# Handoff of the three short-convolution results (q, k, v) from the Vector engine to the Scalar engine's SiLU

A Trainium2 kernel in raw Bass, reviewed for correctness before it was run.

## The reference

~~~python
import jax, jax.numpy as jnp
from jax import lax
import numpy as np
D_MODEL = 1024
BATCH = 1
SEQ = 512
DEPTH = 1
MEM_LEN = 256
MIX_W = D_MODEL // 2
N_BRANCH = 4
CONV_W = MIX_W
CONV_K = 31
DN_HEADS = 4
DN_HEAD_DIM = MIX_W // DN_HEADS
DN_CONV_K = 4
DN_CHUNK = 64
GM_W = MIX_W
GM_GROUPS = 4
GM_CHUNK = 128
POOL_W = MIX_W
POOL_WINDOWS = (2, 4, 8, 16)
POOL_GROUPS = len(POOL_WINDOWS)
XA_HEADS = 4
XA_HEAD_DIM = D_MODEL // XA_HEADS
FFN_W = 4 * D_MODEL
IN_W = 2 * CONV_W + 4 * MIX_W + 2 * DN_HEADS + 2 * GM_W + POOL_W + N_BRANCH * D_MODEL
kernel_name = 'hybrid_gated_conv_deltanet_gmlp_pool_trunk'
def rmsnorm(x, g, eps=1e-6):
    xf = x.astype(jnp.float32)
    y = xf * lax.rsqrt(jnp.mean(xf * xf, axis=-1, keepdims=True) + eps)
    return (y * g.astype(jnp.float32)).astype(x.dtype)
def layernorm(x, g, b, eps=1e-5):
    xf = x.astype(jnp.float32)
    mu = jnp.mean(xf, axis=-1, keepdims=True)
    var = jnp.mean(jnp.square(xf - mu), axis=-1, keepdims=True)
    y = (xf - mu) * lax.rsqrt(var + eps)
    return (y * g.astype(jnp.float32) + b.astype(jnp.float32)).astype(x.dtype)
def causal_dwconv(x, w):
    K, C = w.shape
    return lax.conv_general_dilated(x, w[:, None, :].astype(x.dtype), window_strides=(1,),
                                    padding=[(K - 1, 0)],
                                    dimension_numbers=('NWC', 'WIO', 'NWC'),
                                    feature_group_count=C)
def gated_delta_rule(q, k, v, g, beta):
    B, S, H, Dk = q.shape
    Dv = v.shape[-1]
    C = DN_CHUNK
    N = S // C
    f32 = jnp.float32
    q = q.astype(f32)
    k = k.astype(f32)
    q = q * lax.rsqrt(jnp.sum(q * q, -1, keepdims=True) + 1e-6) * (Dk ** -0.5)
    k = k * lax.rsqrt(jnp.sum(k * k, -1, keepdims=True) + 1e-6)
    def chunks(t):
        t = t.astype(f32).reshape((B, N, C, H) + t.shape[3:])
        return jnp.moveaxis(t, 3, 2)
    q, k, v, g, beta = chunks(q), chunks(k), chunks(v), chunks(g), chunks(beta)
    gam = jnp.cumsum(g, axis=-1)
    causal = jnp.tril(jnp.ones((C, C), bool))
    strict = jnp.tril(jnp.ones((C, C), bool), -1)
    decay = jnp.exp(jnp.where(causal, gam[..., :, None] - gam[..., None, :], -jnp.inf))
    kb = k * beta[..., None]
    a = jnp.where(strict, jnp.einsum('bnhid,bnhjd->bnhij', kb, k) * decay, 0.0)
    rhs = jnp.concatenate([v * beta[..., None], kb * jnp.exp(gam)[..., None]], axis=-1)
    sol = lax.linalg.triangular_solve(a + jnp.eye(C, dtype=f32), rhs, left_side=True,
                                      lower=True, unit_diagonal=True)
    u, w = sol[..., :Dv], sol[..., Dv:]
    attn = jnp.einsum('bnhid,bnhjd->bnhij', q, k) * decay
    q_dec = q * jnp.exp(gam)[..., None]
    g_last = gam[..., -1]
    k_dec = k * jnp.exp(g_last[..., None] - gam)[..., None]
    def step(state, xs):
        u_n, w_n, attn_n, qd_n, kd_n, gl_n = xs
        v_new = u_n - jnp.einsum('bhck,bhkv->bhcv', w_n, state)
        o_n = (jnp.einsum('bhck,bhkv->bhcv', qd_n, state)
               + jnp.einsum('bhij,bhjv->bhiv', attn_n, v_new))
        state = (state * jnp.exp(gl_n)[..., None, None]
                 + jnp.einsum('bhck,bhcv->bhkv', kd_n, v_new))
        return state, o_n
    xs = tuple(jnp.moveaxis(t, 1, 0) for t in (u, w, attn, q_dec, k_dec, g_last))
    state0 = jnp.zeros((B, H, Dk, Dv), f32)
    _, o = lax.scan(step, state0, xs)
    return jnp.transpose(o, (1, 0, 3, 2, 4)).reshape(B, S, H, Dv)
def multiscale_pool(x):
    B, S, C = x.shape
    Cg = C // POOL_GROUPS
    xf = x.astype(jnp.float32).reshape(B, S, POOL_GROUPS, Cg)
    cs = jnp.cumsum(xf, axis=1)
    cs_pad = jnp.concatenate([jnp.zeros((B, 1, POOL_GROUPS, Cg), jnp.float32), cs], axis=1)
    t = jnp.arange(S)
    outs = []
    for gi, win in enumerate(POOL_WINDOWS):
        upper = cs[:, :, gi]
        lower = jnp.concatenate([jnp.zeros((B, win - 1, Cg), jnp.float32),
                                 cs_pad[:, :S - win + 1, gi]], axis=1)
        count = jnp.minimum(t + 1, win).astype(jnp.float32)[None, :, None]
        outs.append((upper - lower) / count)
    return (jnp.stack(outs, axis=2) - xf).astype(x.dtype)
def hybrid_mixer(h, w_in, conv_a_w, conv_a_b, ln_a_g, ln_a_b, dn_conv_w, dn_a_log, dn_dt_bias,
                 dn_norm_g, gm_ln_g, gm_ln_b, gm_ws, gm_bs, pool_w, pool_scale, w_branch, w_out):
    B, S, _ = h.shape
    f32 = jnp.float32
    z = h @ w_in
    sizes = [2 * CONV_W, MIX_W, MIX_W, MIX_W, MIX_W, DN_HEADS, DN_HEADS, 2 * GM_W, POOL_W,
             N_BRANCH * D_MODEL]
    idx = np.cumsum(sizes)[:-1].tolist()
    a_in, dq, dk, dv, dgate, dbeta, da, gm_in, pool_in, gate_in = jnp.split(z, idx, axis=-1)
    a1, a2 = jnp.split(a_in, 2, axis=-1)
    a = a1 * jax.nn.sigmoid(a2)
    a = causal_dwconv(a, conv_a_w) + conv_a_b
    a = jax.nn.silu(layernorm(a, ln_a_g, ln_a_b))
    qkv = jax.nn.silu(causal_dwconv(jnp.concatenate([dq, dk, dv], axis=-1), dn_conv_w))
    q, k, v = jnp.split(qkv, 3, axis=-1)
    heads = lambda t: t.reshape(B, S, DN_HEADS, DN_HEAD_DIM)
    beta = jax.nn.sigmoid(dbeta.astype(f32))
    g = -jnp.exp(dn_a_log.astype(f32)) * jax.nn.softplus(da.astype(f32) + dn_dt_bias.astype(f32))
    o = gated_delta_rule(heads(q), heads(k), heads(v), g, beta)
    o = rmsnorm(o, dn_norm_g) * jax.nn.silu(heads(dgate).astype(f32))
    o = o.reshape(B, S, MIX_W).astype(h.dtype)
    u, vg = jnp.split(jax.nn.gelu(gm_in, approximate=False), 2, axis=-1)
    vg = layernorm(vg, gm_ln_g, gm_ln_b)
    vc = vg.reshape(B, S // GM_CHUNK, GM_CHUNK, GM_GROUPS, GM_W // GM_GROUPS)
    ws = gm_ws * jnp.tril(jnp.ones((GM_CHUNK, GM_CHUNK), gm_ws.dtype))
    mixed = jnp.einsum('gts,bnsgc->bntgc', ws, vc) + gm_bs.T[:, :, None]
    c = u * mixed.reshape(B, S, GM_W)
    p = multiscale_pool(pool_in)
    p = jnp.einsum('bsgc,gcd->bsgd', p, pool_w).reshape(B, S, POOL_W) * pool_scale
    gates = jax.nn.sigmoid(gate_in).reshape(B, S, N_BRANCH, D_MODEL)
    br = jnp.stack([a, o, c, p], axis=2)
    proj = jnp.einsum('bsnc,ncd->bsnd', br, w_branch)
    merged = jnp.sum(gates * proj, axis=2)
    return merged @ w_out
def memory_cross_attention(h, mem, norm_mem, wq, wkv, wo):
    B, S, _ = h.shape
    M = mem.shape[1]
    m = rmsnorm(mem, norm_mem)
    q = (h @ wq).reshape(B, S, XA_HEADS, XA_HEAD_DIM)
    k, v = jnp.split(m @ wkv, 2, axis=-1)
    k = k.reshape(B, M, XA_HEADS, XA_HEAD_DIM)
    v = v.reshape(B, M, XA_HEADS, XA_HEAD_DIM)
    s = jnp.einsum('bshd,bmhd->bhsm', q, k).astype(jnp.float32) * (XA_HEAD_DIM ** -0.5)
    pr = jax.nn.softmax(s, axis=-1).astype(v.dtype)
    o = jnp.einsum('bhsm,bmhd->bshd', pr, v).reshape(B, S, D_MODEL)
    return o @ wo
def squared_relu_mlp(h, w1, w2):
    return jnp.square(jax.nn.relu(h @ w1)) @ w2
def setup_inputs(seed: int = 0) -> dict:
    key = jax.random.key(seed)
    ks = jax.random.split(key, 40)
    f32 = jnp.float32
    L, D = DEPTH, D_MODEL
    nrm = lambda i, shape, scale: jax.random.normal(ks[i], shape, f32) * scale
    gain = lambda i, shape: 1.0 + 0.1 * jax.random.normal(ks[i], shape, f32)
    dt = jnp.exp(jax.random.uniform(ks[10], (L, DN_HEADS), f32) * (np.log(0.1) - np.log(0.001))
                 + np.log(0.001))
    return {
        'x': nrm(0, (BATCH, SEQ, D), 1.0),
        'mem': nrm(1, (BATCH, MEM_LEN, D), 1.0),
        'norm_mix': gain(2, (L, D)),
        'w_in': nrm(3, (L, D, IN_W), D ** -0.5),
        'conv_a_w': nrm(4, (L, CONV_K, CONV_W), CONV_K ** -0.5),
        'conv_a_b': nrm(5, (L, CONV_W), 0.02),
        'ln_a_g': gain(6, (L, CONV_W)),
        'ln_a_b': nrm(7, (L, CONV_W), 0.02),
        'dn_conv_w': nrm(8, (L, DN_CONV_K, 3 * MIX_W), DN_CONV_K ** -0.5),
        'dn_a_log': jnp.log(jax.random.uniform(ks[9], (L, DN_HEADS), f32, 1.0, 16.0)),
        'dn_dt_bias': dt + jnp.log(-jnp.expm1(-dt)),
        'dn_norm_g': gain(11, (L, DN_HEAD_DIM)),
        'gm_ln_g': gain(12, (L, GM_W)),
        'gm_ln_b': nrm(13, (L, GM_W), 0.02),
        'gm_ws': nrm(14, (L, GM_GROUPS, GM_CHUNK, GM_CHUNK), GM_CHUNK ** -0.5),
        'gm_bs': gain(15, (L, GM_GROUPS, GM_CHUNK)),
        'pool_w': nrm(16, (L, POOL_GROUPS, POOL_W // POOL_GROUPS, POOL_W // POOL_GROUPS),
                      (POOL_W // POOL_GROUPS) ** -0.5),
        'pool_scale': gain(17, (L, POOL_W)),
        'w_branch': nrm(18, (L, N_BRANCH, MIX_W, D), MIX_W ** -0.5),
        'w_out': nrm(19, (L, D, D), D ** -0.5),
        'norm_xa': gain(20, (L, D)),
        'norm_mem': gain(21, (L, D)),
        'xa_wq': nrm(22, (L, D, D), D ** -0.5),
        'xa_wkv': nrm(23, (L, D, 2 * D), D ** -0.5),
        'xa_wo': nrm(24, (L, D, D), D ** -0.5),
        'norm_mlp': gain(25, (L, D)),
        'mlp_w1': nrm(26, (L, D, FFN_W), D ** -0.5),
        'mlp_w2': nrm(27, (L, FFN_W, D), FFN_W ** -0.5),
        'norm_f': gain(28, (D,)),
    }
def reference(x, mem, norm_mix, w_in, conv_a_w, conv_a_b, ln_a_g, ln_a_b, dn_conv_w, dn_a_log,
              dn_dt_bias, dn_norm_g, gm_ln_g, gm_ln_b, gm_ws, gm_bs, pool_w, pool_scale, w_branch,
              w_out, norm_xa, norm_mem, xa_wq, xa_wkv, xa_wo, norm_mlp, mlp_w1, mlp_w2, norm_f):
    for l in range(DEPTH):
        x = x + hybrid_mixer(rmsnorm(x, norm_mix[l]), w_in[l], conv_a_w[l], conv_a_b[l], ln_a_g[l],
                             ln_a_b[l], dn_conv_w[l], dn_a_log[l], dn_dt_bias[l], dn_norm_g[l],
                             gm_ln_g[l], gm_ln_b[l], gm_ws[l], gm_bs[l], pool_w[l], pool_scale[l],
                             w_branch[l], w_out[l])
        x = x + memory_cross_attention(rmsnorm(x, norm_xa[l]), mem, norm_mem[l], xa_wq[l],
                                       xa_wkv[l], xa_wo[l])
        x = x + squared_relu_mlp(rmsnorm(x, norm_mlp[l]), mlp_w1[l], mlp_w2[l])
    return rmsnorm(x, norm_f)
_drawn_inputs = setup_inputs
def setup_inputs(seed=0):
    import zlib
    import numpy as np
    out = dict(_drawn_inputs(seed))
    spreads = {}
    factors = {'conv_a_b': 4.802,
     'ln_a_b': 8.0,
     'gm_ln_g': 2.718,
     'gm_ln_b': 8.0,
     'norm_xa': 6.385,
     'norm_mem': 4.121}
    for name, (base, spread) in spreads.items():
        noise = np.random.default_rng([zlib.crc32(name.encode()), seed]).standard_normal(out[name].shape)
        drawn = base * np.exp(spread * noise) if base else spread * noise
        out[name] = __import__('jax').numpy.asarray(drawn.astype(out[name].dtype))
    for name, factor in factors.items():
        out[name] = (out[name] * factor).astype(out[name].dtype)
    return out
~~~

## The kernel before

This version failed with a semaphore race:

~~~text
SemaphoreRace: Activation (I-3957) waits for semaphore $154 conv_q >= 1, which can be met by DVE (I-5543) (incremented it to 1) and also by DVE (I-5544) (incremented it to 3): on hardware the wait may pass after either.
~~~

Parts that the change does not touch are left out, as marked.

~~~python
from contextlib import ExitStack
import numpy as np
import concourse.bass as bass
from concourse import mybir
P = 128
D = 1024
T = 512
MEM = 256
KT = D // P
NT = T // P
MIX = D // 2
MT = MIX // P
HEADS = 4
CK = 31
PADC = 32
FFN = 4 * D
RING = 3
F32 = mybir.dt.float32
F32R = mybir.dt.float32r
ACT = mybir.ActivationFunctionType
ALU = mybir.AluOpType
X = mybir.AxisListType.X
PHASES = [("conv", 8), ("pool", 4), ("gm", 8), ("qkv", 12), ("merge_p", 12), ("merge_c", 12),
          ("dgate", 4), ("merge_o", 12), ("merge_a", 12), ("out", 8), ("kv", 16), ("q", 8),
          ("wo", 8), ("w1", 32), ("w2", 32)]
CONV_LATE = 24
FIRST = {}
NU = 0
# ... lines 29 to 31 left out
TAKE = {"dgate": 0, "out": 4, "kv": 12, "q": 28, "wo": 36, "w1": 44}
COLS = {}
# ... lines 34 to 39 left out
NCOLS = _at
CONST = {}
# ... lines 42 to 46 left out
NCONST = _at
# ... lines 48 to 71 left out
def trunk(nc, wall, x_t, mem_t, w_bd, cols_d, rows_d, gains_d, ws_t, pool_w, const_d, norm_f, out):
    with ExitStack() as ctx:
        def sb(name, shape, dt=F32):
            return ctx.enter_context(nc.sbuf_tensor(name, shape, dt))
        def sem(name):
            return ctx.enter_context(nc.semaphore(name))
# ... lines 78 to 100 left out
        ps = ctx.enter_context(nc.psum_tensor("ps", [P, 8, T], F32))
# ... lines 102 to 141 left out
        names = ("const_in params_in h_low_even h_low_odd x_col x_root x_inv x_rows y_mm x2_in mem_in "
                 "early_in f_in out_sent sq_ready sq_added sum_ready std_ready h_ready h_hi bd_hi bd_split "
                 "bd_ready bd_exp bd_act gelu_ready pooled pool_mm pool_scaled p_hi p_split vt_ready "
                 "vn_std vn_ready mix_ready c_ready c_hi c_split conv_q silu_ready sig2_ready qkv_t "
                 "qkv_tok qk_sq qk_std qk_norm qk_back qk_feat gamrow gb_ready gam_ready egr_ready dec_pre "
                 "dec_exp attn_mm a_mm x0_ready y0_mm lv_t lv_masked lv_p lv_y lv_x lv_xt v_tok o_sum "
# ... lines 148 to 182 left out
        def _(pe):
            def three(dst, st_hi, st_lo, mv_hi, mv_lo, first, last):
                nc.tensor.matmul(dst, st_hi, mv_hi, start=first, stop=False, skip_group_check=True)
                nc.tensor.matmul(dst, st_hi, mv_lo, start=False, stop=False, skip_group_check=True)
                return nc.tensor.matmul(dst, st_lo, mv_hi, start=False, stop=last, skip_group_check=True)
            def unit(slot, bank, ready, n=T, hi=ahi, lo=alo):
                fhi = hi[:, :, :].rearrange("p a c -> p (a c)")
# ... lines 190 to 209 left out
            def merge(name, n, ready):
                first = FIRST[name]
                with pe.Fori(0, 4) as i:
# ... lines 213 to 226 left out
                    last.then_inc(unit_done, 1)
            def mean_square(src, n, ready, tell):
                pe.wait_ge(ready, 1)
                nc.tensor.matmul(ps[:, 7, 0:n], ones, src, start=True, stop=True).then_inc(tell, 1)
            pe.wait_ge(s["const_in"], 16)
            pe.wait_ge(s["sum_ready"], 1)
# ... lines 233 to 280 left out
            pe.wait_ge(s["dec_pre"], 4)
            for n, src in enumerate((4, 2, 3)):
                for h in range(HEADS):
                    if n:
                        pe.wait_ge(s["v_tok"] if n == 1 else s["qkv_tok"], h + 1)
                    for c in range(NT):
                        last = nc.tensor.transpose(ps[:, 4 + h, c * P:(c + 1) * P],
                                                   tiles(src)[:, h, c * P:(c + 1) * P], ident)
                    last.then_inc(s["qkv_t"], 1)
            merge("merge_c", 1, s["c_split"])
# ... lines 291 to 481 left out
                for half in range(2):
                    last = three(ps[:, 2 * t + half, :], ahi[:, slot, t * P:(t + 1) * P],
                                 alo[:, slot, t * P:(t + 1) * P], whi[:, slot, half * T:(half + 1) * T],
                                 wlo[:, slot, half * T:(half + 1) * T], start, stop)
                return last
            def w2_unit(k, slot, start):
                pe.wait_ge(lo_ready, k + FIRST["w2"] + 1)
                pe.wait_ge(s["h1_split"], k + 1)
                for t in range(NT):
                    last = w2_product(slot, t, start, False)
                last.then_inc(unit_done, 1)
            w2 = FIRST["w2"]
            w2_unit(0, w2 % RING, True)
            for k, slot, _ in units(pe, w2 + 1, 28):
                w2_unit(k + 1, slot, False)
            pe.wait_ge(lo_ready, NU)
            pe.wait_ge(s["h1_split"], 32)
            for t in range(NT):
                for k in range(29, 32):
                    last = w2_product((w2 + k) % RING, t, False, k == 31)
                last.then_inc(s["y_mm"], 1)
        @block.scalar
        def _(act):
            steps = Steps(act, act_step)
            act.sem_inc(z_free, 3)
            act.sem_inc(gate_free, 2)
            act.dma_start(const[:, :], const_d).then_inc(s["const_in"], 16)
            act.dma_start(cols[:, :], cols_d).then_inc(s["params_in"], 16)
            act.dma_start(rows[:, :], rows_d.partition_broadcast(P)).then_inc(s["params_in"], 16)
            act.dma_start(wbd[:, :], w_bd).then_inc(s["params_in"], 16)
            act.dma_start(gains, gains_d.partition_broadcast(P)).then_inc(s["early_in"], 16)
            act.dma_start(ws, ws_t).then_inc(s["early_in"], 16)
            act.dma_start(pw, pool_w).then_inc(s["early_in"], 16)
            def high(slot, turn):
                act.wait_ge(raw_in[slot], (turn + 1) * 16)
                nc.scalar.activation(whi[:, slot, :], raw[:, slot, :], ACT.Copy).then_inc(hi_ready, 1)
            def feed(first, k, slot, turn):
                act.wait_ge(unit_done, k + first + 1)
                high(slot, turn + 1)
            def feed_units(first, count):
                for k, slot, turn in units(act, first, count):
                    feed(first, k, slot, turn)
            def z_units(first, count, dst):
                for k, slot, turn in units(act, first, count):
                    act.wait_ge(unit_done, k + first + 1)
                    nc.scalar.activation(zflat[:, bass.ds((k + dst) * T, T)], ps[:, slot, :],
                                         ACT.Copy).then_inc(z_free, 1)
                    high(slot, turn + 1)
            def merge(name, n):
                first = FIRST[name]
                with act.Fori(0, 4) as i:
                    for j in range(RING):
                        slot, turn = (first + j) % RING, i + (first + j) // RING
                        act.wait_ge(unit_done, i * 3 + first + j + 1)
                        if j < 2:
                            act.wait_ge(merged, i * 2 + 8 * n + 2)
                            nc.scalar.activation(sig[:, j, :], ps[:, j, :], ACT.Sigmoid).then_inc(gate_free, 1)
                        high(slot, turn + 1)
            def split_high(dst, src, tell, scale=1.0):
                nc.scalar.activation(dst, src, ACT.Copy, scale=scale).then_inc(tell, 1)
            for k in range(KT):
                act.wait_ge(x_in[k // 2], 16)
                if k >= 2:
                    act.wait_ge(s["sq_added"], k - 1)
                nc.scalar.activation(sq3[:, k % 2, :], xin[:, k, :], ACT.Square).then_inc(s["sq_ready"], 1)
            act.wait_ge(s["params_in"], 48)
            act.wait_ge(s["x_col"], 1)
            nc.scalar.activation(r_ln[:, 0:4], ps[:, 7, 0:4], ACT.Sqrt, bias=col("eps6"), scale=1.0 / D).then_inc(s["x_root"], 1)
            high(0, 0)
            for k in range(KT):
                act.wait_ge(s["h_hi"], k + 1)
                split_high(ahi[:, k, :], xin[:, k, :], s["h_ready"])
            nc.scalar.activation(bdhi[:, :], wbd[:, :], ACT.Copy).then_inc(s["bd_hi"], 1)
            for u in range(1, RING):
                high(u, 0)
            z_units(0, 8, 24)
            act.wait_ge(z_free, 3 + 8)
            nc.scalar.activation(buf[:, 6, :], buf[:, 6, :], ACT.Sigmoid).then_inc(s["sig2_ready"], 1)
            act.wait_ge(s["bd_exp"], 1)
            nc.scalar.activation(s5, s6, ACT.Exp, scale=-1.0).then_inc(s["bd_act"], 1)
            nc.scalar.activation(rows[:, 0:4], rows[:, 0:4], ACT.Exp).then_inc(s["bd_act"], 1)
            act.wait_ge(s["bd_exp"], 2)
            nc.scalar.activation(s6, s5, ACT.Ln).then_inc(s["bd_act"], 1)
            act.wait_ge(s["bd_ready"], 1)
            nc.scalar.activation(beta, ps[:, 4, 0:32].rearrange("p (t e) -> p e t", e=8)[:, 0:4, :],
                                 ACT.Sigmoid).then_inc(s["bd_act"], 1)
            z_units(8, 12, 0)
            act.wait_ge(z_free, 3 + 20)
            for n in (1, 0):
                nc.scalar.activation(buf[:, 1 + n, :], buf[:, 1 + n, :], ACT.Gelu).then_inc(s["gelu_ready"], 1)
            act.wait_ge(s["pool_mm"], 4)
            for g in range(4):
                nc.scalar.activation(z[:, g, :], ps[:, 4 + g, :], ACT.Copy, scale=col("pool_s", g)).then_inc(s["pool_scaled"], 1)
            act.wait_ge(s["pool_scaled"], 4)
            for g in range(4):
                split_high(bhi[:, g, :], z[:, g, :], s["p_hi"])
            z_units(20, 4, 12)
            act.wait_ge(s["vn_var"], 1)
            nc.scalar.activation(r_ln[:, 0:4], r_ln[:, 0:4], ACT.Sqrt, bias=col("eps5")).then_inc(s["vn_std"], 1)
            z_units(24, 8, 16)
            for n in range(3):
                act.wait_ge(s["conv_q"], n + 1)
                nc.scalar.activation(buf[:, 2 + n, :], buf[:, 2 + n, :], ACT.Silu).then_inc(s["silu_ready"], 1)
            act.wait_ge(s["c_ready"], 8)
            for h in range(HEADS):
                act.wait_ge(s["gamrow"], h + 2)
                nc.scalar.activation(tiles(6)[:, h, :], ps[:, 4 + h, :], ACT.Exp).then_inc(s["egr_ready"], 1)
            act.wait_ge(s["decay_ready"], 1)
            nc.scalar.activation(kbe_s, gam, ACT.Exp).then_inc(s["bd_act"], 1)
            nc.scalar.activation(kd_s, kd_s, ACT.Exp).then_inc(s["bd_act"], 1)
            nc.scalar.activation(egl, egl, ACT.Exp).then_inc(s["bd_act"], 1)
            for h in range(HEADS):
                nc.scalar.activation(tiles(0)[:, h, :], tiles(0)[:, h, :], ACT.Exp, scale=-1.0).then_inc(s["dec_exp"], 1)
            for h in range(HEADS):
                nc.scalar.activation(tiles(5)[:, h, :], tiles(5)[:, h, :], ACT.Exp).then_inc(s["dec_exp"], 1)
            merge("merge_p", 0)
            act.wait_ge(unit_done, FIRST["merge_c"])
            for g in range(4):
                split_high(bhi[:, g, :], tiles(1)[:, g, :], s["c_hi"])
            for n in range(2):
                for h in range(HEADS):
                    act.wait_ge(s["qkv_t"], 4 * n + h + 5)
                    if n == 0:
                        act.wait_ge(s["c_split"], 4)
                    else:
                        act.wait_ge(s["qkv_t"], 8)
                    nc.scalar.activation(tiles(1 + n)[:, h, :], ps[:, 4 + h, :], ACT.Copy).then_inc(s["qkv_tok"], 1)
            for n in range(2):
                act.wait_ge(s["qkv_tok"], 4 * n + 4)
                act.wait_ge(s["qkv_t"], 12)
                nc.scalar.activation(buf[:, 3 + n, :], buf[:, 1 + n, :], ACT.Square).then_inc(s["qk_sq"], 1)
            for n in range(2):
                act.wait_ge(s["qk_std"], n + 1)
                nc.scalar.activation((s7, s8)[n], (s7, s8)[n], ACT.Sqrt).then_inc(s["std_ready"], 1)
            merge("merge_c", 1)
            for n in range(2):
                for h in range(HEADS):
                    act.wait_ge(s["qk_back"], 4 * n + h + 1)
                    nc.scalar.activation(tiles(3 + n)[:, h, :], ps[:, h, :], ACT.Copy).then_inc(s["qk_feat"], 1)
            with act.Fori(0, 5) as lv:
                for h in range(HEADS):
                    act.wait_ge(s["lv_xt"], lv * 4 + h + 1)
                    nc.scalar.activation(tiles(3)[:, h, :], ps[:, 4 + h, :], ACT.Copy).then_inc(s["lv_x"], 1)
            for h in range(HEADS):
                act.wait_ge(s["wt_mm"], h + 1)
                nc.scalar.activation(tiles(1)[:, h, :], ps[:, 4 + h, :], ACT.Copy, scale=-1.0).then_inc(s["wt_ready"], 1)
            for c in range(NT):
                act.wait_ge(s["o_mm"], c + 1)
                nc.scalar.activation(tiles(0)[:, c, :], ps[:, 2 + c % 2, :], ACT.Copy).then_inc(s["o_tok"], 1)
            act.wait_ge(s["o_tok"], NT)
            nc.scalar.activation(buf[:, 4, :], buf[:, 0, :], ACT.Square).then_inc(s["o_sq"], 1)
            act.wait_ge(s["o_sum"], 1)
            nc.scalar.activation(s5, s5, ACT.Sqrt, bias=col("eps6"), scale=1.0 / P).then_inc(s["o_std"], 1)
            feed_units(FIRST["dgate"], 4)
            act.wait_ge(taken, 3 + 4)
            nc.scalar.activation(buf[:, 6, :], buf[:, 6, :], ACT.Silu).then_inc(s["dg_silu"], 1)
            for h in range(HEADS):
                act.wait_ge(s["o_feat"], h + 1)
                split_high(bhi[:, h, :], tiles(1)[:, h, :], s["o_hi"])
            act.wait_ge(s["ca_var"], 1)
            nc.scalar.activation(r_ln[:, 0:4], r_ln[:, 0:4], ACT.Sqrt, bias=col("eps5")).then_inc(s["ca_std"], 1)
            merge("merge_o", 2)
            for f in range(4):
                act.wait_ge(s["ca_back"], f + 1)
                nc.scalar.activation(tiles(3)[:, f, :], ps[:, 4 + f, :], ACT.Silu, bias=col("ln_a_b", f),
                                     scale=col("ln_a_g", f)).then_inc(s["ca_silu"], 1)
            act.wait_ge(s["ca_silu"], 4)
            for f in range(4):
                split_high(bhi[:, f, :], tiles(3)[:, f, :], s["a_hi"])
            act.wait_ge(s["o_feat"], 4)
            act.dma_start(xin, x_t).then_inc(s["x2_in"], 16)
            act.dma_start(buf[:, 4, :], mem_t).then_inc(s["mem_in"], 16)
            act.wait_ge(s["mem_in"], 16)
            nc.scalar.activation(buf[:, 5, :], buf[:, 4, :], ACT.Square).then_inc(s["mem_sq"], 1)
            merge("merge_a", 3)
            act.wait_ge(unit_done, FIRST["out"] - 1)
            for k in range(KT):
                if k == 6:
                    act.wait_ge(merged, 2 + 32)
                    act.dma_start(sig[:, :, :].rearrange("p a c -> p (a c)"), norm_f.partition_broadcast(P)).then_inc(s["f_in"], 16)
                split_high(ahi[:, k, :], stream[:, k, :], s["m_hi"])
            act.wait_ge(unit_done, FIRST["out"])
            for k in range(KT):
                split_high(bhi[:, k // 2, (k % 2) * MEM:(k % 2 + 1) * MEM], buf[:, 4, k * MEM:(k + 1) * MEM],
                           s["m_hi2"], col("norm_mem", k))
            act.wait_ge(s["mem_sum"], 1)
            nc.scalar.activation(rstd[:, 0:MEM], ps[:, 7, 0:MEM], ACT.Sqrt, bias=col("eps6"), scale=1.0 / D).then_inc(s["mem_std"], 1)
            def residual_units(name, tell):
                first = FIRST[name]
                act.sem_inc(tell, 1)
                for k, slot, turn in units(act, first, 8):
                    feed(first, k, slot, turn)
                    act.wait_ge(taken, k + 3 + TAKE[name] + 1)
                    nc.scalar.activation(sq3[:, slot, :], at(stream, k), ACT.Square).then_inc(tell, 1)
            residual_units("out", s["x1_sq"])
            for k, slot, turn in units(act, FIRST["kv"], 8):
                feed(FIRST["kv"], k, slot, turn)
                nc.scalar.activation(at(ahi, k), at(stream, k), ACT.Copy,
                                     scale=cols[:, bass.ds(k + COLS["norm_xa"], 1)]).then_inc(s["x1_hi"], 1)
            feed_units(FIRST["kv"] + 8, 8)
            act.wait_ge(s["x1_sum"], 1)
            nc.scalar.activation(sq[:, 1, :], ps[:, 7, :], ACT.Sqrt, bias=col("eps6"), scale=1.0 / D).then_inc(s["x1_std"], 1)
# ... lines 684 to 707 left out
            for k in range(KT):
                dst = bhi if k < 4 else ahi
                split_high(dst[:, k, :], stream[:, k, :], s["x2_hi"], col("norm_mlp", k))
            feed_units(FIRST["w1"], 1)
            act.wait_ge(s["x2_sum"], 1)
# ... lines 713 to 748 left out
        def _(dve):
            v = nc.vector
            steps = Steps(dve, dve_step)
            done = steps.done
            dve.sem_inc(taken, 3)
            dve.sem_inc(merged, 2)
            def split_low(dst, src, hi, tell, scale=None):
                if scale is None:
                    v.tensor_tensor(dst, src, hi.bitcast(F32), ALU.subtract).then_inc(tell, 1)
                else:
                    v.scalar_tensor_tensor(out=dst, in0=src, scalar=scale, in1=hi.bitcast(F32), op0=ALU.mult,
                                           op1=ALU.subtract).then_inc(tell, 1)
            def add_squares(src, ready, added, total):
                for k in range(KT):
                    dve.wait_ge(ready, k + 1)
                    if k == 0:
                        v.tensor_copy(sq[:, 0, :], src[:, 0, :]).then_inc(added, 1)
                    else:
                        dve.wait_ge(added, k)
                        v.tensor_tensor(sq[:, 0, :], sq[:, 0, :], src[:, k % 2, :], ALU.add).then_inc(
                            total if k == KT - 1 else added, 1)
            def take(name, fn):
# ... lines 771 to 793 left out
            dve.wait_ge(s["sig2_ready"], 1)
            done(v.tensor_tensor(a_pad[:, :, PADC - 1:PADC - 1 + T], tiles(7), tiles(6), ALU.mult))
            def conv_step(tap):
                for t in range(4):
                    done(v.scalar_tensor_tensor(out=a_acc[:, t, :], in0=a_pad[:, t, bass.ds(tap, T)],
                                                scalar=cols[:, bass.ds(tap + (COLS["conv_w"] + t * PADC), 1)],
                                                in1=a_acc[:, t, :], op0=ALU.mult, op1=ALU.add))
            def conv_taps(first, n):
                with dve.Fori(0, n) as i:
                    steps.enter(i, 4)
                    conv_step(i + first)
                steps.leave(n)
            conv_taps(0, 4)
            dve.wait_ge(s["bd_ready"], 1)
            da = ps[:, 4, 0:32].rearrange("p (t e) -> p e t", e=8)[:, 4:8, :]
            v4 = lambda ap: ap.rearrange("p (h c) -> p h c", h=HEADS)
            done(v.tensor_tensor(v4(g_col), da, rows[:, 4:8].unsqueeze(2).to_broadcast([P, 4, 4]), ALU.add))
            v.scalar_tensor_tensor(out=s6, in0=g_col, scalar=-1.0, in1=g_col, op0=ALU.mult, op1=ALU.max).then_inc(s["bd_exp"], 1)
            done(v.tensor_scalar(g_col, g_col, 0.0, None, ALU.max))
            dve.wait_ge(s["bd_act"], 1)
            v.tensor_scalar(s5, s5, 1.0, None, ALU.add).then_inc(s["bd_exp"], 1)
            dve.wait_ge(s["bd_act"], 3)
            done(v.tensor_tensor(g_col, g_col, s6, ALU.add))
            v.scalar_tensor_tensor(out=v4(g_col), in0=v4(g_col), scalar=-1.0,
                                   in1=rows[:, 0:4].unsqueeze(2).to_broadcast([P, 4, 4]), op0=ALU.mult,
                                   op1=ALU.mult).then_inc(s["gb_ready"], 1)
            conv_taps(4, 12)
            dve.wait_ge(z_free, 3 + 12)
            dve.wait_ge(s["early_in"], 48)
            src = z[:, 0:4, :]
            for lv, dst in enumerate((tmp_a, tmp_b, tmp_a, tmp_b)):
                sh = 1 << lv
                done(v.tensor_copy(dst[:, lv:4, 0:sh], src[:, lv:4, 0:sh]))
                done(v.tensor_tensor(dst[:, lv:4, sh:T], src[:, lv:4, sh:T], src[:, lv:4, 0:T - sh], ALU.add))
                src = dst
            first16 = small[:, 8:12, :]
            for g in range(4):
                sums = (tmp_a, tmp_b)[g % 2][:, g, :]
                done(v.tensor_tensor(first16[:, g, :], sums[:, 0:16], head_inv[:, g, :], ALU.mult))
                done(v.tensor_tensor(first16[:, g, :], first16[:, g, :], z[:, g, 0:16], ALU.subtract))
                done(v.scalar_tensor_tensor(out=z[:, g, :], in0=sums, scalar=1.0 / (2 << g), in1=z[:, g, :],
                                            op0=ALU.mult, op1=ALU.subtract))
                ins = v.tensor_copy(z[:, g, 0:16], first16[:, g, :])
                if g < 3:
                    done(ins)
                else:
                    ins.then_inc(s["pooled"], 1)
            done(v.tensor_tensor(ws.rearrange("p (g t) -> p g t", g=4), ws.rearrange("p (g t) -> p g t", g=4),
                                 tri.unsqueeze(1).to_broadcast([P, 4, P]), ALU.mult))
            conv_taps(16, 3)
            def short_conv(dst, srcs, n, last_tell):
                for h in range(4):
                    w = lambda j: col("dn_w", (n * 4 + h) * 4 + j)
                    done(v.tensor_scalar(dst[:, h, :], srcs[:, h, :], w(3), None, ALU.mult))
                    for j in range(3):
                        sh = 3 - j
                        ins = v.scalar_tensor_tensor(out=dst[:, h, sh:T], in0=srcs[:, h, 0:T - sh], scalar=w(j),
                                                     in1=dst[:, h, sh:T], op0=ALU.mult, op1=ALU.add)
                        if last_tell is not None and h == 3 and j == 2:
                            ins.then_inc(last_tell, 1)
                        else:
                            done(ins)
            def layer_norm(ready, dst, var, std, tell=None):
                for t in range(NT):
                    dve.wait_ge(ready, t + 1)
                    done(v.bn_stats(stat[:, 0:6], ps[:, 4 + t, :]))
                    done(v.bn_aggr(mv[:, 2 * t:2 * t + 2], stat[:, 0:6]))
                v.tensor_copy(r_ln[:, 0:4], mv[:, 0:8].rearrange("p (t e) -> p t e", e=2)[:, :, 1]).then_inc(var, 1)
                dve.wait_ge(std, 1)
                done(v.reciprocal(r_ln[:, 0:4], r_ln[:, 0:4]))
                for t in range(NT):
                    ins = v.tensor_scalar(dst[:, t, :], ps[:, 4 + t, :], mv[:, 2 * t:2 * t + 1], r_ln[:, t:t + 1],
                                          ALU.subtract, ALU.mult)
                    if t == NT - 1 and tell is not None:
                        ins.then_inc(tell, 1)
                    else:
                        done(ins)
            for g in range(4):
                dve.wait_ge(s["p_hi"], g + 1)
                split_low(blo[:, g, :], z[:, g, :], bhi[:, g, :], s["p_split"])
            layer_norm(s["vt_ready"], tiles(2), s["vn_var"], s["vn_std"])
            b2 = tiles(2)
            done(v.tensor_tensor(b2, b2, gm_g.unsqueeze(1).to_broadcast([P, 4, T]), ALU.mult))
            v.tensor_tensor(b2, b2, gm_b.unsqueeze(1).to_broadcast([P, 4, T]), ALU.add).then_inc(s["vn_ready"], 1)
            dve.wait_ge(z_free, 3 + 24)
            short_conv(tmp_b, tiles(3), 0, None)
            conv_taps(19, 3)
            dve.wait_ge(z_free, 3 + 28)
            short_conv(tiles(3), tiles(4), 1, None)
            conv_taps(22, 2)
            dve.wait_ge(z_free, 3 + 32)
            short_conv(tiles(4), tiles(5), 2, None)
            for g in range(4):
                dve.wait_ge(s["mix_ready"], g + 1)
                bias = gm_bias[:, g * P:(g + 1) * P].unsqueeze(1).to_broadcast([P, 4, P])
                v.tensor_tensor(tmp_a[:, g, :].rearrange("p (n t) -> p n t", n=4),
                                ps[:, 4 + g, :].rearrange("p (n t) -> p n t", n=4), bias, ALU.add).then_inc(s["c_ready"], 1)
            dve.wait_ge(s["c_ready"], 4)
            for g in range(4):
                v.tensor_tensor(tiles(1)[:, g, :], tiles(1)[:, g, :], tmp_a[:, g, :], ALU.mult).then_inc(s["c_ready"], 1)
            for n, (dst, src) in enumerate(((2, 7),)):
                v.tensor_copy(buf[:, dst, :], buf[:, src, :]).then_inc(s["conv_q"], 1)
            dve.sem_inc(s["conv_q"], 2)
            bcol = lambda ap, h: ap[:, 4 * h:4 * h + 4].unsqueeze(2).to_broadcast([P, 4, P])
            b16 = lambda ap: ap.unsqueeze(2).to_broadcast([P, 16, P])
            m3 = lambda k: buf[:, k, :].rearrange("p (n t) -> p n t", n=16)
            dve.wait_ge(s["gamrow"], 1)
            v.tensor_copy(gam, ps[:, 4, 0:16]).then_inc(s["gam_ready"], 1)
            dve.wait_ge(s["gam_ready"], 1)
            dve.wait_ge(s["bd_act"], 4)
            for h in range(HEADS):
                dve.wait_ge(s["egr_ready"], h + 1)
                row = ps[:, 4 + h, :].rearrange("p (c t) -> p c t", c=4)
                done(v.tensor_copy(egl[:, 4 * h:4 * h + 4], row[:, :, P - 1]))
                v.tensor_tensor(mats(5)[:, h], row, bcol(gam, h), ALU.subtract).then_inc(s["dec_pre"], 1)
            dve.wait_ge(s["dec_pre"], 4)
            done(v.tensor_scalar(buf[:, 0, :], buf[:, 5, :], 0.0, None, ALU.max))
            done(v.tensor_scalar(buf[:, 5, :], buf[:, 5, :], 0.0, None, ALU.min))
            v.tensor_tensor(kd_s, egl, gam, ALU.subtract).then_inc(s["decay_ready"], 1)
            def merge(name, n, taps=0, behind=None):
                first = FIRST[name]
                def body(i):
                    dve.wait_ge(unit_done, i * 3 + first + 3)
                    dve.wait_ge(gate_free, i * 2 + 8 * n + 4)
                    for e in range(2):
                        dst = stream[:, :, :].rearrange("p a c -> p (a c)")[:, bass.ds(i * 2 * T + e * T, T)]
                        if n == 0:
                            v.tensor_tensor(dst, sig[:, e, :], ps[:, 2 + e, :], ALU.mult).then_inc(merged, 1)
                        else:
                            done(v.tensor_tensor(sq[:, e, :], sig[:, e, :], ps[:, 2 + e, :], ALU.mult))
                            v.tensor_tensor(dst, dst, sq[:, e, :], ALU.add).then_inc(merged, 1)
                    dve.wait_ge(merged, i * 2 + 8 * n + 4)
                turns = 4 if behind is None else 3
                with dve.Fori(0, turns) as i:
                    steps.enter(i, 4 * taps + (0 if n == 0 else 2))
                    for j in range(taps):
                        conv_step(i * taps + CONV_LATE + j)
                    body(i)
                steps.leave(turns)
                if behind is not None:
                    behind()
                    body(3)
            merge("merge_p", 0, 2)
            for g in range(4):
                dve.wait_ge(s["c_hi"], g + 1)
                split_low(blo[:, g, :], tiles(1)[:, g, :], bhi[:, g, :], s["c_split"])
            for h in range(HEADS):
                dve.wait_ge(s["qkv_t"], h + 1)
                v.tensor_tensor(mats(7)[:, h], ps[:, 4 + h, :].rearrange("p (c t) -> p c t", c=4), bcol(beta, h),
                                ALU.mult).then_inc(s["v_tok"], 1)
            dve.wait_ge(s["dec_exp"], 8)
            done(v.tensor_tensor(m3(0), m3(0), strict.unsqueeze(1).to_broadcast([P, 16, P]), ALU.mult))
            done(v.tensor_tensor(m3(0), m3(0), b16(beta), ALU.mult))
            done(v.tensor_tensor(kbe_s, kbe_s, beta, ALU.mult))
            for n, r in enumerate((s7, s8)):
                dve.wait_ge(s["qk_sq"], n + 1)
                done(v.tensor_reduce(r, m3(3 + n), X, ALU.add))
                v.tensor_scalar(r, r, 1e-6, None, ALU.add).then_inc(s["qk_std"], 1)
            for n, r in enumerate((s7, s8)):
                dve.wait_ge(s["std_ready"], 1 + n)
                done(v.reciprocal(r, r))
                if n == 0:
                    done(v.tensor_scalar(r, r, float(P) ** -0.5, None, ALU.mult))
                v.tensor_tensor(m3(1 + n), m3(1 + n), b16(r), ALU.mult).then_inc(s["qk_norm"], 1)
            merge("merge_c", 1)
            done(v.tensor_tensor(m3(5), m3(5), tri.unsqueeze(1).to_broadcast([P, 16, P]), ALU.mult))
            for h in range(HEADS):
                dve.wait_ge(s["a_mm"], h + 1)
                done(v.tensor_tensor(mats(0)[:, h], mats(0)[:, h], ps[:, h, :].rearrange("p (c t) -> p c t", c=4), ALU.mult))
                if h == 0:
                    dve.wait_ge(s["qk_feat"], 4)
                    done(v.tensor_tensor(buf[:, 6, :], buf[:, 6, :], buf[:, 3, :], ALU.mult))
                    dve.wait_ge(s["attn_mm"], 4)
                done(v.tensor_tensor(mats(3)[:, h], mats(0)[:, h], level0.unsqueeze(1).to_broadcast([P, 4, P]), ALU.mult))
                v.tensor_tensor(mats(3)[:, h], ident.unsqueeze(1).to_broadcast([P, 4, P]), mats(3)[:, h],
                                ALU.subtract).then_inc(s["x0_ready"], 1)
            for h in range(HEADS):
                v.tensor_tensor(mats(5)[:, h], mats(5)[:, h], ps[:, 4 + h, :].rearrange("p (c t) -> p c t", c=4),
                                ALU.mult).then_inc(s["gram_ready"], 1)
            for h in range(HEADS):
                dve.wait_ge(s["y0_mm"], h + 1)
                v.tensor_copy(tiles(4)[:, h, :], ps[:, h, :]).then_inc(s["lv_y"], 1)
            t_m = buf[:, 1, 0:1024].rearrange("p (h c t) -> p h c t", h=HEADS, c=NT)
            for lv in range(6):
                mask = const[:, CONST["levels"] + lv * 64:CONST["levels"] + (lv + 1) * 64].unsqueeze(1).to_broadcast([P, 4, 64])
                for h in range(HEADS):
                    dve.wait_ge(s["lv_t"], lv * 4 + h + 1)
                    v.tensor_tensor(t_m[:, h], ps[:, 4 + h, 0:256].rearrange("p (c t) -> p c t", c=4), mask,
                                    ALU.mult).then_inc(s["lv_masked"], 1)
                for h in range(HEADS):
                    dve.wait_ge(s["lv_p"], lv * 4 + h + 1)
                    half = right_half(tiles(4)[:, h, :], 2 << lv)
                    got = ps[:, h, 0:256].rearrange("p (b c) -> p b c", c=2 << lv)
                    v.tensor_tensor(half, half, got, ALU.subtract).then_inc(s["lv_y"], 1)
            dve.wait_ge(s["lv_x"], 20)
            v.tensor_tensor(m3(3), m3(2), b16(kbe_s), ALU.mult).then_inc(s["kbe_ready"], 1)
            v.tensor_tensor(m3(2), m3(2), b16(kd_s), ALU.mult).then_inc(s["kbe_ready"], 1)
            egl_hc = egl.rearrange("p (h c) -> p h c", h=HEADS)
            for c in range(NT):
                old, new = state[:, (c + 1) % 2], state[:, c % 2]
                dve.wait_ge(s["v_mm"], c + 1)
                if c:
                    dve.wait_ge(s["o_mm"], c)
                v.tensor_copy(vnew[:, :, :], ps[:, 0, :].rearrange("p (h t) -> p h t", h=4)).then_inc(s["v_ready"], 1)
                if c < NT - 1:
# ... lines 999 to 1004 left out
                    else:
                        v.tensor_copy(new, upd).then_inc(s["s_ready"], 1)
            dve.sem_inc(s["ca_ready"], 1)
            dve.wait_ge(s["o_sq"], 1)
            done(v.tensor_reduce(s5, m3(4), X, ALU.add))
            dve.sem_inc(s["o_sum"], 1)
            dve.wait_ge(s["o_std"], 1)
            done(v.reciprocal(s5, s5))
# ... lines 1013 to 1156 left out
def kernel(x, mem, norm_mix, w_in, conv_a_w, conv_a_b, ln_a_g, ln_a_b, dn_conv_w, dn_a_log, dn_dt_bias,
# ... lines 1158 to 1186 left out
    args = {n: nc.dram_tensor(n, a.shape, mybir.dt.from_np(a.dtype), kind="ExternalInput").ap() for n, a in arrays.items()}
    args["out"] = nc.dram_tensor("out", (1, T, D), F32, kind="ExternalOutput").ap()
# ... lines 1189 to 1192 left out
~~~

## The change

The q, k and v short convolutions run early on the Vector engine. k goes straight into `buf` slot 3 and v into slot 4, while q waits in `tmp_b` until slot 2 is free of the gMLP branch. One copy then moves q into slot 2, and that copy alone raises `conv_q`. The Scalar engine waits once for it and applies SiLU to slots 2, 3 and 4.

~~~diff
--- before.py
+++ after.py
@@ -578,10 +578,10 @@
             z_units(20, 4, 12)
             act.wait_ge(s["vn_var"], 1)
             nc.scalar.activation(r_ln[:, 0:4], r_ln[:, 0:4], ACT.Sqrt, bias=col("eps5")).then_inc(s["vn_std"], 1)
             z_units(24, 8, 16)
+            act.wait_ge(s["conv_q"], 1)
             for n in range(3):
-                act.wait_ge(s["conv_q"], n + 1)
                 nc.scalar.activation(buf[:, 2 + n, :], buf[:, 2 + n, :], ACT.Silu).then_inc(s["silu_ready"], 1)
             act.wait_ge(s["c_ready"], 8)
             for h in range(HEADS):
                 act.wait_ge(s["gamrow"], h + 2)
@@ -890,11 +890,9 @@
                                 ps[:, 4 + g, :].rearrange("p (n t) -> p n t", n=4), bias, ALU.add).then_inc(s["c_ready"], 1)
             dve.wait_ge(s["c_ready"], 4)
             for g in range(4):
                 v.tensor_tensor(tiles(1)[:, g, :], tiles(1)[:, g, :], tmp_a[:, g, :], ALU.mult).then_inc(s["c_ready"], 1)
-            for n, (dst, src) in enumerate(((2, 7),)):
-                v.tensor_copy(buf[:, dst, :], buf[:, src, :]).then_inc(s["conv_q"], 1)
-            dve.sem_inc(s["conv_q"], 2)
+            v.tensor_copy(buf[:, 2, :], buf[:, 7, :]).then_inc(s["conv_q"], 1)
             bcol = lambda ap, h: ap[:, 4 * h:4 * h + 4].unsqueeze(2).to_broadcast([P, 4, P])
             b16 = lambda ap: ap.unsqueeze(2).to_broadcast([P, 16, P])
             m3 = lambda k: buf[:, k, :].rearrange("p (n t) -> p n t", n=16)
             dve.wait_ge(s["gamrow"], 1)
~~~

## The check

The check is the build for the chip, then a run in the instruction-level simulator with its race detector on. The run must end, and the outputs must be finite and agree with the reference within bounds. The ways it can end:

A. it passes
B. a data race: two accesses to the same memory (SBUF, PSUM or DRAM) that nothing orders, a PSUM bank conflict among them
C. a semaphore race: a wait that different increments can meet, or an increment or clear that is not ordered with a wait and can change what the wait sees
D. deadlock or hang: instructions wait on each other for ever, whether the build finds the cycle, the simulator stops, or the run times out
E. NaN or inf turns up in an output or on the way
F. wrong values: finite, but they differ from the reference by more than the check allows
G. a read of memory that was never written or still holds another tile's data, or an access out of bounds
H. the build refuses the kernel: no space, an operand or instruction that the hardware rules do not allow, or a check of the builder such as low-precision accumulation
I. the chip stops the program with an error

## The review, before the run

**Semaphore `conv_q` (the reported fault).** Before, `tensor_copy` raised it to 1 and `dve.sem_inc(s["conv_q"], 2)` raised it to 3. A bare increment runs on the sequencer and does not wait for the copy. The Trainium skill's PSUM page says that such an increment is no completion signal for an engine instruction dispatched ahead of it. So `>= 1` could pass before slot 2 was written.

Now there is one increment, attached to `v.tensor_copy(buf[:, 2, :], buf[:, 7, :])`, and one visible wait, `act.wait_ge(s["conv_q"], 1)`. Neither is in a hardware loop. Total 1, wanted 1: nothing else shown can meet the wait. A waiter for 2 or 3 in the omitted PE lines would hang, but PE's natural gate is `silu_ready`, still raised three times.

**Does one wait cover slots 3 and 4?** `short_conv(tiles(3), tiles(4), 1, None)` and `short_conv(tiles(4), tiles(5), 2, None)` pass `None`, so every instruction goes through `done(ins)`. Dependent chains such as the pooling adds need `done` to wait at once. Both results have therefore landed before the copy issues, and the order is DVE step wait, copy, `conv_q`, ACT.

**Slot 2 reuse.** It held the normalized gMLP half, which PE reads for the mixing matmuls. DVE passes `mix_ready` for g = 0..3 before the copy. The gelu and the transposes of slot 2 lie behind `vt_ready`.

**Slot 7 source.** q is in `tmp_b`. ACT's Exp writes `tiles(6)` only after `c_ready >= 8`, which fits `tmp_a` = slot 6 and `tmp_b` = slot 7. Between convolution and copy DVE writes only `tmp_a`, `a_acc` and slots 1, 3 and 4, and ACT writes only slots 4 and 5 of `buf`. `mats(7)` is overwritten much later by the same engine.

**Inputs of the convolutions.** ACT writes q to tiles 12..15 and k, v to 16..23. DVE waits `z_free` at 3+24, 3+28 and 3+32, matching 8+12+4, then 4, then 4 units. Slot 3 is overwritten with k only after q was consumed, and slot 4 with v only after k was consumed. The shifts 3, 2, 1 with `w(0..2)` plus `w(3)` give the causal four-tap filter.

**Consumers.** PE transposes `(4, 2, 3)`, that is v, q, k. ACT copies q on `qkv_t` 5..8 and k on 9..12. `tiles(1)` waits for `c_split`, and `tiles(2)` waits for `qkv_t >= 8`. Squares into slots 3 and 4 wait for `qkv_t >= 12`. `dec_pre >= 4` also comes after the ACT exponentials that follow the SiLUs.

**Deadlock.** ACT waits for `conv_q` before `gamrow`. DVE reaches the copy without any ACT work that follows that wait. The old report shows both increments executed, so the path up to the copy completes.

**Long convolution.** The taps are 4+12+3+3+2 = 24 = `CONV_LATE`, then 4 turns of 2, so 32 in all. The last window ends at 31+511 = 542, inside the padded row as it is filled. `steps.enter(i, 4 * taps + ...)` gives 8 for `merge_p`, matching eight `done` calls.

**Other bare increments.** `z_free`, `gate_free`, `taken`, `merged` and `x1_sq` are seeded before the engine increments. `o_sum` follows a `done`, and `ca_ready` comes long after the `done` calls of the convolution. None repeats the old pattern of an engine increment followed by an unordered bare one.

**PSUM.** In banks 4 to 7, ACT and DVE take turns through `egr_ready`. The shared reads of bank 4 for beta and g are separated by `bd_exp >= 2`.

**Numerics.** The same arithmetic as before; only the signalling changed.

The least trusted place is the stretch after the SiLUs, from PE's omitted lines through the transposes and the delta rule. The previous report may have stopped the check before that stretch was judged, and PE's waits there are not all visible.

A 0.74, B 0.08, C 0.07, D 0.03, E 0.01, F 0.04, G 0.01, H 0.01, I 0.01

Forecast: A.

## The result

The version passed the check.

## Why

**`conv_q` is now unambiguous.** Before, the copy into slot 2 raised the semaphore to 1 when it completed. `dve.sem_inc(s["conv_q"], 2)` then raised it to 3. Nothing made that bare increment wait for the copy, and had it landed first the value would have been 2. The failing run named both: "incremented it to 1" and "incremented it to 3".

The new code has one increment, attached to `v.tensor_copy(buf[:, 2, :], buf[:, 7, :])`, and one visible wait, `act.wait_ge(s["conv_q"], 1)`. Neither is in a loop, so one increment meets one wait. The wait can pass only after slot 2 is written.

Three small slips would break this (none run):
- Keeping `n + 1` in the wait would hang ACT at 2.
- Keeping the bare increment beside the copy would leave the same ambiguity.
- Raising `conv_q` with a bare increment alone would let SiLU read slot 2 while the copy is in flight.

**Slots 3 and 4 need no signal of their own.** `short_conv(tiles(3), tiles(4), 1, None)` and `short_conv(tiles(4), tiles(5), 2, None)` come earlier in DVE order, and with `None` every instruction goes through `done(ins)`. Each tap reads the `dst` that the previous tap wrote, so `done` has to order them. Its body is left out, and the pass supports this reading. Moving the copy above the third convolution would release SiLU on slot 4 too early (not run).

**Slot 2 is free when the copy lands.** DVE waits `mix_ready` for 1 to 4 before it. PE's reads are left out, and the race detector accepted them.

**The inputs are counted.** `z_free` starts at 3. ACT adds 8, 12, 4 and 8, which makes 35 = 3+32, the last wait before the third convolution. All of these come before ACT's wait on `conv_q`.

**No cycle.** In ACT order, the visible ACT signals that DVE needs before the copy (`sig2_ready`, `bd_act`, `z_free`, `p_hi`, `vn_std`, and `early_in` through DMAs that ACT issues) come from instructions that stand before `act.wait_ge(s["conv_q"], 1)`. The earlier report showed both old DVE increments executing, so that path had already been reached.

**Transposes after SiLU.** PE waits `dec_pre` at 4 before it transposes slots 4, 2 and 3. `dec_pre` follows `egr_ready`, whose Exp instructions stand after the SiLUs in ACT order. Whether this chain or a `silu_ready` wait in PE's omitted lines gives the order is not visible.

**What decides.** The earlier run failed on this semaphore, and the run with this change passed. That change removed the second increment and merged the waits. The pass covers the later stretch and the values, which the earlier run did not settle. No run tries the pieces of the edit separately, so their shares rest on the code.

## On a chip

No run on a chip is shown. The pass covers the simulator's ordering model and its numerics. Real engine timing and the accuracy of ScalarE's table functions, which the Trainium skill's page on activation LUTs says are fitted to error budgets, remain to be measured there.

## The review in hindsight

The forecast was right. The deciding step was the count "Total 1, wanted 1", together with the remark that the remaining increment is attached to the copy itself. The next step was also needed: it asked whether one wait could cover slots 3 and 4, and answered from the `None` argument and `done(ins)`.

One weakness is real but did no harm. That `done` waits at once was inferred from dependent chains, because the `Steps` lines are left out, yet the conclusion "Both results have therefore landed before the copy issues" was stated as settled. Likewise, "The same arithmetic as before" could not show that the values were right, since the earlier run had ended in a race report. The review did mark the unjudged stretch as its least trusted place.

## What to carry to other kernels

When an instruction's completion and a later bare increment on the same engine raise one semaphore and nothing orders the two, a low threshold can be met by either, and the detector refused that here. Attach the only increment to the last producing instruction and wait once for it. Check that every earlier producer the wait is meant to cover is earlier compute of that same engine, or has been waited for on that engine before the last one issues. When merging signals, count increments against every remaining waiter, so that none still asks for the old total.
